# A change to a kernel

A Trainium2 kernel in Tile. Each change is traced through the code before it is run; then its result is given, and at the end why.

## The inputs

From the reference program:

~~~python
D_MODEL = 1024
BATCH = 1
SEQ = 256
DEPTH = 2
CHUNK = 64
N_A_LAYERS = DEPTH // 2
N_B_LAYERS = DEPTH - N_A_LAYERS
A_HEADS = 8
A_HEAD_K = 128
A_HEAD_V = 128
A_QK_WIDTH = A_HEADS * A_HEAD_K
A_V_WIDTH = A_HEADS * A_HEAD_V
A_CONV = 4
A_CONV_WIDTH = 2 * A_QK_WIDTH + A_V_WIDTH
A_IN_WIDTH = 2 * A_QK_WIDTH + 2 * A_V_WIDTH + 2 * A_HEADS
B_HEADS = 16
B_HEAD_DIM = 64
B_WIDTH = B_HEADS * B_HEAD_DIM
LEFT_CHUNKS = 8
BAND = (LEFT_CHUNKS + 1) * CHUNK
REL_CLIP = 256
FFN_DIM = 2816
FFN_CONV = 3
EPS = 1e-6
NEG_INF = -1e30
DEPTH_2 = 1
CTX_LEN = 256
GRID_W = 64
RET_HEADS = 4
RET_DK = 128
RET_DV = 128
RET_CHUNK = 128
RET_W = RET_HEADS * RET_DV
RET_SCALE = RET_DK ** -0.5
ATT_HEADS = 8
ATT_KV_HEADS = 2
ATT_GROUP = ATT_HEADS // ATT_KV_HEADS
ATT_HD = 64
ATT_W = ATT_HEADS * ATT_HD
ATT_SCALE = ATT_HD ** -0.5
Q_BLOCK = 128
MIX_W = RET_W + ATT_W
D_FF = 4 * D_MODEL
ROPE_BASE = 10000.0
RQ_OFF = 0
RK_OFF = RQ_OFF + RET_HEADS * RET_DK
RG_OFF = RV_OFF + RET_W
def setup_inputs(seed=0):
    out = dict(first_inputs(seed))
    for name, value in second_inputs(seed + 1).items():
        if name != "x":
            out[name + "_2"] = value
    return out
def setup_inputs(seed=0):
    import zlib
    import numpy as np
    out = dict(_drawn_inputs(seed))
    spreads = {}
    factors = {'a_out_norm': 4.377,
     'kv_norm': 8.0,
     'b_norm': 8.0,
     'b_rel_bias': 4.945,
     'f_norm': 2.922,
     'f_conv_b': 5.925,
     'final_norm': 2.784,
     'norm1_g_2': 8.0,
     'norm2_g_2': 8.0,
     'ret_gn_g_2': 8.0,
     'q_norm_g_2': 8.0,
     'k_norm_g_2': 8.0,
     'final_norm_g_2': 2.738}
    for name, (base, spread) in spreads.items():
        noise = np.random.default_rng([zlib.crc32(name.encode()), seed]).standard_normal(out[name].shape)
        drawn = base * np.exp(spread * noise) if base else spread * noise
        out[name] = jnp.asarray(drawn.astype(out[name].dtype))
    for name, factor in factors.items():
        out[name] = (out[name] * factor).astype(out[name].dtype)
    return out
~~~

## The kernel

This version passes the check below. Parts that the changes do not touch are left out, as marked.

~~~python
from contextlib import ExitStack, contextmanager
import numpy as np
import concourse.bass as bass
import concourse.tile as tile
from concourse import bacc, mybir
from concourse._compat import with_exitstack
from concourse.bass_utils import run_bass_kernel_spmd
F32 = mybir.dt.float32
F32R = mybir.dt.float32r
AF = mybir.ActivationFunctionType
ALU = mybir.AluOpType
AX = mybir.AxisListType
PSUM = bass.MemoryType.PSUM
S = 256
D = 1024
KD = 8
FF = 2816
KF = 22
FF2 = 4096
EPS = 1e-6
GAINS = ["a_norm", "f_norm0", "f_norm1", "kv_norm", "b_norm", "final_norm",
         "norm1", "norm2", "final2"]
COLS = {}
# ... lines 24 to 30 left out
NPAR = _off
CMAT = ["tri", "suf", "maskM", "maskA"] + [f"lo{1 << i}" for i in range(7)]
def const_mats():
    r = np.arange(128)
    i, j = r[:, None], r[None, :]
    m = {}
    m["tri"] = (i <= j).astype(np.float32)
    m["suf"] = (i > j).astype(np.float32)
    m["maskM"] = np.where(i > j, 0.0, 1e30).astype(np.float32)
    m["maskA"] = np.where(j >= i, 0.0, -1e30).astype(np.float32)
    for e in range(7):
        s = 1 << e
        m[f"lo{s}"] = ((j // s % 2 == 0) & (i // s == j // s + 1)).astype(np.float32)
    return np.ascontiguousarray(np.concatenate([m[n] for n in CMAT], axis=1))
def rope_consts():
# ... lines 46 to 51 left out
    col = np.tile(np.arange(64, dtype=f32), 4)
# ... lines 53 to 59 left out
def dist_consts():
    j = np.arange(256)[:, None]
    i = np.arange(256)[None, :]
    m = [np.maximum(i - j, 0), np.maximum(j - i, 0), i + 256 - j, 256 - i + j]
    a = np.stack(m).astype(np.float32)
    return np.ascontiguousarray(a.reshape(4, 2, 128, 256).transpose(2, 0, 1, 3))
def units(w, c):
    k, n = w.shape
    return np.ascontiguousarray(
        w.reshape(k // 128, 128, n // c, c).transpose(2, 1, 0, 3)).reshape(n // c, 128, k // 128 * c)
def prep(x, a_norm, a_w_in, a_conv, a_A_log, a_dt_bias, a_out_norm, a_w_out, kv_norm, w_kv, b_norm,
         b_w_q, b_rel_bias, b_w_out, f_norm, f_w_up, f_conv, f_conv_b, f_w_down, final_norm, c_2,
         ctx_2, c_ctx_2, w_mod_2, b_mod_2, norm1_g_2, norm2_g_2, w_in_2, w_out_2, ret_log_rate_2,
         ret_gn_g_2, q_norm_g_2, k_norm_g_2, w_ff1_2, w_ff2_2, final_norm_g_2):
    def col(v):
        v = np.asarray(v)
        return v.reshape(-1, 128).T
    def bc(v):
        return np.broadcast_to(np.asarray(v).reshape(1, -1), (128, np.asarray(v).size))
    def t8(v):
        return np.ascontiguousarray(v.reshape(S, KD, 128).transpose(2, 1, 0))
# ... lines 81 to 84 left out
    ba_sgn[0:8] = -1.0
    parts = [col(a_norm[0]), col(f_norm[0]), col(f_norm[1]), col(kv_norm), col(b_norm[0]),
             col(final_norm), col(norm1_g_2[0]), col(norm2_g_2[0]), col(final_norm_g_2),
             col(a_conv[0]), col(f_conv[0]), col(f_conv[1]), col(f_conv_b[0]), col(f_conv_b[1]),
# ... lines 89 to 122 left out
    d["w_mod"] = np.ascontiguousarray(w_mod_2[0].T).reshape(48, 128, D)
    d["cb"] = np.ascontiguousarray(bc(c_2[0]))
    d["ccb"] = np.ascontiguousarray(bc(c_ctx_2))
    w = w_in_2[0]
# ... lines 127 to 138 left out
def tile_kernel(ctx: ExitStack, tc: tile.TileContext, I: dict, out: bass.AP, dbg=None, stop=None):
    nc = tc.nc
    dbg = dbg or {}
    V, A, T, G = nc.vector, nc.scalar, nc.tensor, nc.gpsimd
# ... lines 143 to 145 left out
    def after(i, j):
        tc.add_manual_dep(i.ins, j.ins.name, mybir.DependencyInfo(
            mybir.DependencyClass.NoSync, mybir.DependencyReason.DATA), reason="order")
    def act(out, in_, func, **kw):
        def chain(i):
            if state["last"] is not None:
                tc.add_manual_dep(i.ins, state["last"].name, mybir.DependencyInfo(
                    mybir.DependencyClass.NoSync, mybir.DependencyReason.DATA), reason="table sets")
            state["last"] = i.ins
        name = tables.get(func)
        if name and name != state["set"]:
            chain(A.preload_act_table_set(name))
            state["set"] = name
        i = A.activation(out, in_, func, **kw)
        if name:
            chain(i)
        return i
    def dump(name, ap):
        if name in dbg:
            nc.sync.dma_start(out=dbg[name], in_=ap)
    cst = ctx.enter_context(tc.tile_pool(name="cst", bufs=1))
    rawp = ctx.enter_context(tc.tile_pool(name="rawp", bufs=3))
    hip = ctx.enter_context(tc.tile_pool(name="hip", bufs=3))
    lop = ctx.enter_context(tc.tile_pool(name="lop", bufs=3))
    hp = ctx.enter_context(tc.tile_pool(name="hp", bufs=1))
    tp = ctx.enter_context(tc.tile_pool(name="tp", bufs=2))
    cur = {}
    @contextmanager
    def psum(name, mm, **roles):
        with tc.tile_pool(name=name, bufs=1, space=PSUM) as p:
            before = {k: cur.get(k) for k in ("p", "mm", "roles")}
            cur.update(p=p, mm=mm, roles=roles)
            yield
            cur.update(before)
    def axp(shape, name="ax"):
        for tag, (bufs, names) in cur["roles"].items():
            if name in names:
                return cur["p"].tile(shape, F32, name=name, tag=tag, bufs=bufs)
        raise KeyError(name)
    def mmp(name="mm"):
        return cur["p"].tile([128, 2, S], F32, name=name, tag="mm", bufs=cur["mm"])
    par = cst.tile([128, NPAR], F32, name="par", tag="par")
    nc.sync.dma_start(out=par, in_=I["par"])
    h = hp.tile([128, KD, S], F32, name="h", tag="h")
    for p in range(4):
        nc.sync.dma_start(out=h[:, 2 * p:2 * p + 2, :], in_=I["xT"][:, 2 * p:2 * p + 2, :])
    def pc(name, i=0, n=1):
        o = COLS[name][0] + i
        return par[:, o:o + n]
    def gain(name, k):
        return pc("gains", GAINS.index(name) * 8 + k)
    ones = cst.tile([128, 128], F32, name="ones", tag="ones")
    G.memset(ones, 1.0)
    epst = cst.tile([128, 1], F32, name="epst", tag="epst")
    G.memset(epst, EPS)
    modp = ctx.enter_context(tc.tile_pool(name="modp", bufs=1))
    mod = modp.tile([128, 48], F32, name="mod", tag="mod")
    modc = modp.tile([128, 16], F32, name="modc", tag="modc")
    ident = modp.tile([128, 128], F32, name="ident", tag="ident")
    nc.sync.dma_start(out=ident, in_=I["ident"])
    mcp = modp.tile([128, 2, 16], F32, name="mcp", tag="mcp")
    def bc_mid(ap, n):
        return ap.unsqueeze(1).to_broadcast([ap.shape[0], n, ap.shape[1]])
    def wload(src, kt, c, parts=1):
        raw = rawp.tile([128, kt, c], F32, name="raw", tag="raw")
        hi = hip.tile([128, kt, c], F32R, name="whi", tag="whi")
        lo = lop.tile([128, kt, c], F32R, name="wlo", tag="wlo")
        for i in range(parts):
            ks = slice(i * kt // parts, (i + 1) * kt // parts)
            cur["wdma"] = nc.sync.dma_start(out=raw[:, ks], in_=src.rearrange("p (k c) -> p k c", k=kt)[:, ks])
            A.copy(hi[:, ks], raw[:, ks])
            V.tensor_tensor(out=lo[:, ks], in0=raw[:, ks], in1=hi[:, ks], op=ALU.subtract)
        return hi, lo
    def mm3(ps, lh, ll, rh, rl, first, last):
        T.matmul(ps, lh, rh, start=first, stop=False)
        T.matmul(ps, lh, rl, start=False, stop=False)
        T.matmul(ps, ll, rh, start=False, stop=last)
    def proj_T(w, x, kt=KD, c=256):
        (wh, wl), (xh, xl) = w, x
        ps = mmp()
        for j in range(c // 128):
            for k in range(kt):
                cs = slice(j * 128, j * 128 + 128)
                mm3(ps[:, j, :], wh[:, k, cs], wl[:, k, cs], xh[:, k, :], xl[:, k, :],
                    k == 0, k == kt - 1)
        return ps
    def proj_N(w, x):
        (wh, wl), (xh, xl) = w, x
        ps = mmp()
        for t in range(2):
            ts = slice(t * 128, t * 128 + 128)
            for k in range(KD):
                T.matmul(ps[:, t, :], xh[:, k, ts], wh[:, k, :], start=k == 0, stop=False)
                T.matmul(ps[:, t, :], xh[:, k, ts], wl[:, k, :], start=False, stop=False)
                T.matmul(ps[:, t, :], xl[:, k, ts], wh[:, k, :], start=False, stop=k == KD - 1)
        return ps
    def sumsq_add(acc, src_pair, first):
        sq = tp.tile([128, 2, S], F32, name="sq", tag="sq")
        if first:
            act(acc, src_pair, AF.Square)
        else:
            act(sq, src_pair, AF.Square)
            V.tensor_tensor(out=acc, in0=acc, in1=sq, op=ALU.add)
    def rstd_of(ps, n, shape, tag="rstd", bufs=1):
        y = tp.tile(shape, F32, name="ry", tag="ry" + tag, bufs=bufs)
        act(y, ps, AF.Ln, bias=epst, scale=1.0 / n)
        act(y, y, AF.Exp, scale=-0.5)
        t = tp.tile(shape, F32, name="rt", tag="rt" + tag, bufs=bufs)
        act(t, y, AF.Square)
        V.scalar_tensor_tensor(out=t, in0=ps, scalar=n * EPS, in1=t, op0=ALU.add, op1=ALU.mult)
        V.tensor_scalar(out=t, in0=t, scalar1=-0.5 / n, scalar2=1.5, op0=ALU.mult, op1=ALU.add)
        V.tensor_tensor(out=t, in0=t, in1=y, op=ALU.mult)
        return t
    def rstd_fin(acc):
        ps = axp([128, S])
        T.matmul(ps, ones, acc[:, 0, :], start=True, stop=False)
        T.matmul(ps, ones, acc[:, 1, :], start=False, stop=True)
        return rstd_of(ps, D, [128, S])
    def sumsq(src):
        acc = tp.tile([128, 2, S], F32, name="acc", tag="acc", bufs=1)
        for p in range(4):
            sumsq_add(acc, src[:, 2 * p:2 * p + 2, :], p == 0)
        return acc
    xgp = ctx.enter_context(tc.tile_pool(name="xgp", bufs=1))
    def xg_tiles():
        return (xgp.tile([128, KD, S], F32R, name="xgh", tag="xgh"),
                xgp.tile([128, KD, S], F32R, name="xgl", tag="xgl"))
    def split_gain(xg, src, gname, u):
        for k in (2 * u, 2 * u + 1):
            act(xg[0][:, k, :], src[:, k, :], AF.Identity, scale=gain(gname, k))
            V.scalar_tensor_tensor(out=xg[1][:, k, :], in0=src[:, k, :], scalar=gain(gname, k),
                                   in1=xg[0][:, k, :], op0=ALU.mult, op1=ALU.subtract)
    def times_rstd(ps, rstd):
        u = tp.tile([128, 2, S], F32, name="un", tag="xn")
        V.tensor_tensor(out=u, in0=ps, in1=bc_mid(rstd, 2), op=ALU.mult)
        return u
    def split_mod(pool, src, rstd, gm, sh, names=("xh", "xl")):
        xh, xl = (pool.tile([128, KD, S], F32R, name=n, tag=n, bufs=1) for n in names)
        for k in range(KD):
            xn = tp.tile([128, S], F32, name="xm", tag="xn")
            V.scalar_tensor_tensor(out=xn, in0=src[:, k, :], scalar=gm[:, k:k + 1], in1=rstd,
                                   op0=ALU.mult, op1=ALU.mult)
            act(xh[:, k, :], xn, AF.Identity, bias=sh[:, k:k + 1])
            V.scalar_tensor_tensor(out=xl[:, k, :], in0=xn, scalar=sh[:, k:k + 1], in1=xh[:, k, :],
                                   op0=ALU.add, op1=ALU.subtract)
        return xh, xl
    def split_norm(pool, src, rstd, gname, sfx=""):
        xh = pool.tile([128, KD, S], F32R, name="xh", tag="xh" + sfx, bufs=1)
        xl = pool.tile([128, KD, S], F32R, name="xl", tag="xl" + sfx, bufs=1)
        for p in range(4):
            xn = tp.tile([128, 2, S], F32, name="xn", tag="xn")
# ... lines 297 to 304 left out
    def residual(h, u, ps, gate):
        hs = h[:, 2 * u:2 * u + 2, :]
        if gate is None and ps[0] is ps[1]:
            V.tensor_tensor(out=hs, in0=hs, in1=ps[0], op=ALU.add)
        else:
            for j in range(2):
                k = 2 * u + j
                V.scalar_tensor_tensor(out=h[:, k, :], in0=ps[j][:, j, :],
                                       scalar=1.0 if gate is None else gate[:, k:k + 1],
                                       in1=h[:, k, :], op0=ALU.mult, op1=ALU.add)
    def out_residual(wname, x, h, gate=None, nxt=None):
        xg = xg_tiles() if nxt else None
        acc = tp.tile([128, 2, S], F32, name="acc", tag="acc", bufs=1)
        for u in range(4):
            ps = proj_T(wload(I[wname][u], KD, 256), x)
            residual(h, u, [ps] * 2, gate)
            if nxt:
                split_gain(xg, h, nxt, u)
            sumsq_add(acc, h[:, 2 * u:2 * u + 2, :], u == 0)
        return h, acc, xg
    def delta(h):
        with psum("psd", 3, a=(1, ("ax", "rp", "kk", "kp", "kq", "vp", "ss")), z=(2, ("zp", "up", "sp", "wp")),
                  p=(2, ("pp", "xp", "vn", "op"))), \
                tc.tile_pool(name="ph0", bufs=1) as ph, tc.tile_pool(name="ph0b", bufs=2) as pb:
            cm = ph.tile([128, len(CMAT), 128], F32, name="cm", tag="cm")
            nc.sync.dma_start(out=cm, in_=I["cm"].rearrange("p (n c) -> p n c", c=128))
            wba = ph.tile([128, KD, 16], F32, name="wba", tag="P00")
            nc.sync.dma_start(out=wba, in_=I["w_ba"].rearrange("p (k c) -> p k c", k=KD))
            M = {n: cm[:, i, :] for i, n in enumerate(CMAT)}
            epsq = ph.tile([128, 1], F32, name="epsq", tag="epsq")
            G.memset(epsq, EPS * EPS * 128)
            xg = xg_tiles()
            for u in range(4):
                split_gain(xg, h, "a_norm", u)
            w0 = wload(I["w_a"][0], KD, 256, parts=4)
            rstd = rstd_fin(sumsq(h))
            wbh = ph.tile([128, KD, 16], F32R, name="wbh", tag="P01")
            wbl = ph.tile([128, KD, 16], F32R, name="wbl", tag="P10")
# ... lines 343 to 345 left out
            for k in range(KD):
                mm3(ps, wbh[:, k, :], wbl[:, k, :], xg[0][:, k, :], xg[1][:, k, :], k == 0, k == KD - 1)
            bar = ph.tile([16, S], F32, name="bar", tag="P11")
            V.tensor_tensor(out=bar, in0=ps, in1=rstd[0:16, :], op=ALU.mult)
            act(bar, bar, AF.Identity, bias=pc("ba_bias")[0:16, :], scale=pc("ba_sgn")[0:16, :])
            ps = axp([128, 2, 16])
            for c in range(2):
                T.transpose(ps[:, c, :], bar[:, c * 128:c * 128 + 128], ident[0:16, 0:16])
            sm = [128, 2, 16]
            zt = ph.tile(sm, F32, name="zt", tag="zt")
            V.tensor_copy(zt, ps)
            e = ph.tile(sm, F32, name="spe", tag="spe")
            u1 = ph.tile(sm, F32, name="spu", tag="spu")
            cr = ph.tile(sm, F32, name="spc", tag="spc")
# ... lines 360 to 369 left out
            beta = ph.tile([128, 2, 8], F32, name="beta", tag="beta")
            act(beta, e[:, :, 0:8], AF.Exp, scale=-1.0)
            al = ph.tile([128, 8], F32, name="al", tag="al")
            act(al, pc("A_log", 0, 8), AF.Exp)
            g = ph.tile([128, 2, 8], F32, name="g", tag="g")
# ... lines 375 to 383 left out
            gc = ph.tile([128, 2, 8], F32, name="gc", tag="gc")
            V.tensor_copy(gc, ps[:, :, 0:8])
            esuf = ph.tile([128, 8], F32, name="esuf", tag="esuf")
            act(esuf, ps[:, 0, 8:16], AF.Exp)
            nbe = ph.tile([128, 8], F32, name="nbe", tag="nbe")
# ... lines 389 to 394 left out
            gcr = ph.tile([8, S], F32, name="gcr", tag="X00")
            V.tensor_copy(gcr, ps)
            def conv4(ps, j0):
                y = pb.tile([128, 2, S], F32, name="cv", tag="cv")
                for j in range(2):
                    ch = j0 + j
                    act(y[:, j, :], ps[:, j, :], AF.Identity, scale=pc("a_conv", 72 + ch))
                    for s in range(1, 4):
                        V.scalar_tensor_tensor(out=y[:, j, s:], in0=ps[:, j, :S - s],
                                               scalar=pc("a_conv", (3 - s) * 24 + ch),
                                               in1=y[:, j, s:], op0=ALU.mult, op1=ALU.add)
                return y
            kT = ph.tile([128, 8, S], F32, name="kT", tag="kT")
            qT = ph.tile([128, 8, S], F32, name="qT", tag="qT")
            kv4 = [128, 4, 128]
            ke0 = ph.tile([128, 8, 128], F32, name="ke0", tag="ke0")
            kb1 = ph.tile([128, 8, 128], F32, name="kb1", tag="kb1")
            bv = ph.tile([128, 2, 8, 128], F32, name="bv", tag="bv")
            Mt, Pt, at = {}, {}, {}
            er = ph.tile([128, 8, 128], F32, name="er", tag="er")
            def grp(ap, c, hg):
                return ap[:, hg * 4:hg * 4 + 4, c * 128:c * 128 + 128]
            for hg in range(2):
                for c in range(2):
# ... lines 419 to 422 left out
                    a = ph.tile(kv4, F32, name="at", tag=f"at{c}{hg}")
                    m = ph.tile(kv4, F32, name="M", tag=f"M{c}{hg}")
# ... lines 425 to 431 left out
                    if c == 1:
                        act(er[:, hg * 4:hg * 4 + 4, :], rp, AF.Exp)
                    at[c, hg], Mt[c, hg] = a, m
            x = split_norm(ph, h, rstd, "a_norm")
            for u in range(4):
                w = wload(I["w_a"][u], KD, 256) if u else w0
                un = times_rstd(proj_T(w, xg), rstd)
                act(kT[:, 2 * u:2 * u + 2, :], conv4(un, 8 + 2 * u), AF.Silu)
            for u in range(4):
                ks = kT[:, 2 * u:2 * u + 2, :]
                sq = tp.tile([128, 2, S], F32, name="ksq", tag="sq")
                act(sq, ks, AF.Square)
                ps2 = axp([128, 2, S], "zp" if u % 2 else "pp")
                T.matmul(ps2, ones, sq, start=True, stop=True)
                r = tp.tile([128, 2, S], F32, name="kr", tag="xn")
# ... lines 447 to 462 left out
            for hg in range(2):
                for c in range(2):
# ... lines 465 to 467 left out
                    for hh in range(4):
                        hd = hg * 4 + hh
                        if c == 0:
                            act(ke0[:, hd, :], kp[:, hh, :], AF.Identity, scale=esuf[:, hd:hd + 1])
                        else:
                            act(kb1[:, hd, :], kp[:, hh, :], AF.Identity, scale=nbe[:, hd:hd + 1])
            mbuf = [xgp.tile([128, 4, 4, 128], F32, name="mbuf", tag=t) for t in ("xgh", "xgl")]
            nm = 0
            Xt = {}
            for key in Mt:
                X = ph.tile(kv4, F32, name="X", tag=f"X{key[0]}{key[1]}")
                V.tensor_tensor(out=X, in0=Mt[key], in1=bc_mid(M["lo1"], 4), op=ALU.mult)
                V.tensor_tensor(out=X, in0=bc_mid(ident, 4), in1=X, op=ALU.subtract)
                P = ph.tile(kv4, F32, name="P", tag=f"P{key[0]}{key[1]}")
                V.transpose(out=P, in_=X)
                Xt[key], Pt[key] = X, P
            for s in (2, 4, 8, 16, 32, 64):
                for key in Mt:
# ... lines 486 to 492 left out
                    z = tp.tile(kv4, F32, name="Z", tag="xn")
# ... lines 494 to 499 left out
                    if s < 64:
                        Xn = X
                        if s < 32:
                            V.transpose(out=Xn, in_=Pn)
                        else:
                            xp = axp(kv4, "xp")
                            for hh in range(4):
# ... lines 507 to 514 left out
            for hg in range(2):
                for c in range(2):
                    kq = axp(kv4, "kq")
                    for hh in range(4):
                        cs = slice(c * 128, c * 128 + 128)
                        T.matmul(kq[:, hh, :], kT[:, hg * 4 + hh, cs], qT[:, hg * 4 + hh, cs],
                                 start=True, stop=True)
                    V.tensor_tensor(out=at[c, hg], in0=kq, in1=at[c, hg], op=ALU.mult)
                V.tensor_tensor(out=er[:, hg * 4:hg * 4 + 4, :], in0=er[:, hg * 4:hg * 4 + 4, :],
                                in1=grp(qT, 1, hg), op=ALU.mult)
            for u in range(4):
# ... lines 526 to 533 left out
                for j in range(2):
                    for c in range(2):
                        hd = 2 * u + j
                        act(bv[:, c, hd, :], vp[:, c, j, :], AF.Identity,
                                     scale=beta[:, c, hd:hd + 1])
            for hg in range(2):
                H = [hg * 4 + hh for hh in range(4)]
# ... lines 541 to 543 left out
                u0 = ph.tile(kv4, F32, name="u0", tag=f"X0{hg}")
# ... lines 545 to 548 left out
                s1 = ph.tile(kv4, F32, name="s1", tag=f"X1{hg}")
# ... lines 550 to 553 left out
                wt = ph.tile(kv4, F32, name="wt", tag=f"M0{hg}")
# ... lines 555 to 559 left out
                vn = ph.tile(kv4, F32, name="vn", tag=f"M1{hg}")
                A.copy(vn, vp)
                for c in range(2):
                    op = axp(kv4, "op")
                    for hh in range(4):
                        if c == 0:
                            T.matmul(op[:, hh, :], u0[:, hh, :], at[0, hg][:, hh, :], start=True, stop=True)
                        else:
                            T.matmul(op[:, hh, :], s1[:, hh, :], er[:, H[hh], :], start=True, stop=False)
                            T.matmul(op[:, hh, :], vn[:, hh, :], at[1, hg][:, hh, :], start=False, stop=True)
                    act(at[c, hg], op, AF.Copy)
            zs = ph.tile([128, 8, S], F32, name="zs", tag="kT")
            def gates(u):
                ps = proj_T(wload(I["w_a"][12 + u], KD, 256), x)
                act(zs[:, 2 * u:2 * u + 2, :], ps, AF.Silu)
            gates(0)
            gates(1)
            for hg in range(2):
                for c in range(2):
                    o = at[c, hg]
                    qs = tp.tile(kv4, F32, name="qsq", tag="sq")
                    act(qs, grp(qT, c, hg), AF.Square, scale=EPS ** 0.5 * 128)
                    sq = tp.tile(kv4, F32, name="osq", tag="sq")
                    act(sq, o, AF.Square)
                    ss = axp(kv4, "sp" if c else "op")
                    T.matmul(ss, ones, sq, start=True, stop=False)
                    T.matmul(ss, ones, qs, start=False, stop=True)
                    r = tp.tile(kv4, F32, name="orr", tag="xn")
# ... lines 588 to 592 left out
            yh = ph.tile([128, KD, S], F32R, name="yh", tag="xh")
            yl = ph.tile([128, KD, S], F32R, name="yl", tag="xl")
            for hg in range(2):
                for c in range(2):
                    r = at[c, hg]
                    V.scalar_tensor_tensor(out=r, in0=r, scalar=pc("a_on"), in1=grp(zs, c, hg),
                                           op0=ALU.mult, op1=ALU.mult)
# ... lines 600 to 604 left out
    def conv_ffn(h, acc, xg, l, nxt, also, also_up):
        with psum(f"psf{l}", 6, a=(1, ("ax",))), \
                tc.tile_pool(name=f"pf{l}", bufs=1) as ph, tc.tile_pool(name=f"pf{l}b", bufs=2) as pb:
            rstd = rstd_fin(acc)
            x = split_norm(ph, h, rstd, f"f_norm{l}")
            hh_ = ph.tile([128, KF, S], F32R, name="hidh", tag="hidh")
            hl_ = ph.tile([128, KF, S], F32R, name="hidl", tag="hidl")
            for c in range(KF):
                ps = proj_T(wload(I[f"w_up{l}"][c], KD, 256), xg if c < 3 else x)
                if c < 3:
                    ps = times_rstd(ps, rstd)
                y = pb.tile([128, 2, S], F32, name="fy", tag="fy")
                for j in range(2):
                    ch = j * KF + c
                    act(y[:, j, :], ps[:, j, :], AF.Identity, scale=pc(f"f_conv{l}", 88 + ch),
                                 bias=pc(f"f_b{l}", ch))
                    for s in range(1, 3):
                        V.scalar_tensor_tensor(out=y[:, j, s:], in0=ps[:, j, :S - s],
                                               scalar=pc(f"f_conv{l}", (2 - s) * 44 + ch),
                                               in1=y[:, j, s:], op0=ALU.mult, op1=ALU.add)
                sg = pb.tile([128, S], F32, name="fsg", tag="fsg")
                act(sg, y[:, 0, :], AF.Silu)
                E = V
                E.tensor_tensor(out=sg, in0=sg, in1=y[:, 1, :], op=ALU.mult)
                cur["at"] = A.copy(hh_[:, c, :], sg)
                E.tensor_tensor(out=hl_[:, c, :], in0=sg, in1=hh_[:, c, :], op=ALU.subtract)
                also_up(c)
            return down(f"w_dn{l}", 11, (hh_, hl_), h, nxt=nxt, also=also and (lambda i: also(ph, i)))
    def down(wname, kt, x, h, gate=None, nxt=None, also=None):
        xg = xg_tiles() if nxt else None
        acc = tp.tile([128, 2, S], F32, name="acc", tag="acc", bufs=1)
        xh, xl = x
        for u in range(4):
            pj = [mmp()] * 2 if u else [mmp(), mmp()]
            for i in range(4):
                j, b = (i // 2, i % 2) if u else (i % 2, i // 2)
                wh, wl = wload(I[wname][2 * (2 * u + j) + b], kt, 128)
                if also:
# ... lines 643 to 649 left out
            if nxt:
                split_gain(xg, h, nxt, u)
            sumsq_add(acc, h[:, 2 * u:2 * u + 2, :], u == 0)
        return h, acc, xg
    def chunk_attention(h, acc, xg):
        with psum("psa", 3, s=(2, ("sp",)), p=(2, ("pp",)), o=(1, ("op", "ax"))), \
                tc.tile_pool(name="pa", bufs=1) as ph, tc.tile_pool(name="pab", bufs=2) as pb:
            rstd = rstd_fin(acc)
            rcol = ph.tile([128, 2], F32, name="rcol", tag="rcol")
            rps = axp([128, 2])
            for t in range(2):
                T.matmul(rps[:, t:t + 1], rstd[0:1, 128 * t:128 * t + 128], ones[0:1, 0:1],
                         start=True, stop=True)
            V.tensor_copy(rcol, rps)
            xq = split_norm(ph, h, rstd, "b_norm", "q")
            kT = ph.tile([128, 8, S], F32, name="kT1", tag="kT1")
            qT = ph.tile([128, 8, S], F32, name="qT1", tag="qT1")
            vt = ph.tile([128, 2, D], F32, name="vt", tag="vt")
            oh = ph.tile([128, KD, S], F32R, name="oh", tag="oh")
            ol = ph.tile([128, KD, S], F32R, name="ol", tag="ol")
            def project_k(u):
                ps = proj_T(wload(I["w_k"][u], KD, 256), xg)
                cur["at"] = V.tensor_tensor(out=kT[:, 2 * u:2 * u + 2, :], in0=ps, in1=bc_mid(rstd, 2),
                                            op=ALU.mult)
            def project(u):
                ps = proj_T(wload(I["w_q"][u], KD, 256), xq)
                cur["at"] = A.copy(qT[:, 2 * u:2 * u + 2, :], ps)
                bg(1)
                ps = proj_N(wload(I["w_v"][u], KD, 256), xg)
                for t in range(2):
                    cur["at"] = act(vt[:, t, 256 * u:256 * u + 256], ps[:, t, :], AF.Identity,
                                    scale=rcol[:, t:t + 1])
            def heads(cn):
                rb = pb.tile([128, 2, 384], F32, name="rb", tag="rb")
                nc.sync.dma_start(out=rb, in_=I["rb"][:, 2 * cn:2 * cn + 2, :])
                pts = []
                for e in range(2):
                    pr = slice(64 * e, 64 * e + 64)
                    sp = axp([128, 384], "sp")
                    T.matmul(sp[:, 0:128], qT[pr, cn, 0:128], kT[pr, cn, 0:128], start=True, stop=True)
                    T.matmul(sp[:, 128:384], qT[pr, cn, 128:256], kT[pr, cn, :], start=True, stop=True)
                    s = pb.tile([128, 384], F32, name="s", tag="s", bufs=4)
                    V.scalar_tensor_tensor(out=s, in0=sp, scalar=0.125, in1=rb[:, e, :],
                                           op0=ALU.mult, op1=ALU.add)
                    mx = pb.tile([128, 2], F32, name="mx", tag="mx", bufs=4)
                    V.tensor_reduce(out=mx[:, 0:1], in_=s[:, 0:128], axis=AX.X, op=ALU.max)
                    V.tensor_reduce(out=mx[:, 1:2], in_=s[:, 128:384], axis=AX.X, op=ALU.max)
                    V.tensor_scalar(out=mx, in0=mx, scalar1=-1.0, scalar2=None, op0=ALU.mult)
                    sm = pb.tile([128, 2], F32, name="sm", tag="sm", bufs=4)
                    act(s[:, 0:128], s[:, 0:128], AF.Exp, bias=mx[:, 0:1], accum_out=sm[:, 0:1])
                    act(s[:, 128:384], s[:, 128:384], AF.Exp, bias=mx[:, 1:2],
                                 accum_out=sm[:, 1:2])
                    V.reciprocal(sm, sm)
                    dg = pb.tile([128, 2, 128], F32, name="dg", tag="dg", bufs=3)
                    for t in range(2):
                        V.tensor_scalar(out=dg[:, t, :], in0=ident, scalar1=sm[:, t:t + 1], scalar2=None,
                                        op0=ALU.mult)
                    pp = axp([128, 384], "pp")
                    T.matmul(pp[:, 0:128], s[:, 0:128], dg[:, 0, :], start=True, stop=True)
                    T.matmul(pp[:, 128:256], s[:, 128:256], dg[:, 1, :], start=True, stop=True)
                    T.matmul(pp[:, 256:384], s[:, 256:384], dg[:, 1, :], start=True, stop=True)
                    pt = pb.tile([128, 384], F32, name="pt", tag=f"pt{e}")
                    A.copy(pt, pp)
                    pts.append(pt)
                op = axp([128, S], "op")
                for e in range(2):
                    pr = slice(64 * e, 64 * e + 64)
                    vc = slice(cn * 128 + 64 * e, cn * 128 + 64 * e + 64)
                    T.matmul(op[pr, 0:128], vt[:, 0, vc], pts[e][:, 0:128], start=True, stop=True)
                    T.matmul(op[pr, 128:256], vt[:, 0, vc], pts[e][:, 128:256], start=True, stop=False)
                    T.matmul(op[pr, 128:256], vt[:, 1, vc], pts[e][:, 256:384], start=False, stop=True)
                cur["at"] = A.copy(oh[:, cn, :], op)
                V.tensor_tensor(out=ol[:, cn, :], in0=op, in1=oh[:, cn, :], op=ALU.subtract)
            for u in range(4):
                project_k(u)
                bg(1)
            project(0)
            bg(1)
            for u in range(4):
                if u < 3:
                    project(u + 1)
                    bg(1)
                heads(2 * u)
                bg(1 + (u == 3))
                heads(2 * u + 1)
            return out_residual("w_bo", (oh, ol), h, nxt="f_norm1")
    def modulation(pool, order):
        cb = {}
        for n in ("c", "cc"):
            if n == "c" or min(order) < 16:
                cb[n] = pool.tile([128, D], F32, name=n + "b", tag=n + "b")
                nc.sync.dma_start(out=cb[n], in_=I[n + "b"])
                act(cb[n], cb[n], AF.Silu)
        for j in order:
            raw = pool.tile([128, D], F32, name="mraw", tag="mraw", bufs=2 if "cc" in cb else 3)
            after(nc.sync.dma_start(out=raw, in_=I["w_mod"][j]), cur["at"])
            for i in range(2 if j < 16 else 0):
                cs = slice(512 * i, 512 * i + 512)
                junk = tp.tile([128, 512], F32, name="junk", tag="sq")
                V.scalar_tensor_tensor(out=junk, in0=raw[:, cs], scalar=1.0, in1=cb["cc"][:, cs],
                                       op0=ALU.mult, op1=ALU.mult, accum_out=mcp[:, i, j:j + 1])
            G.tensor_tensor(out=raw, in0=raw, in1=cb["c"], op=ALU.mult)
            yield
            after(A.activation(raw, raw, AF.Identity, accum_out=mod[:, j:j + 1]), cur["at"])
    def mod_end():
        V.tensor_tensor(out=modc, in0=mcp[:, 0, :], in1=mcp[:, 1, :], op=ALU.add)
        V.tensor_tensor(out=modc, in0=modc, in1=pc("b_mod", 0, 16), op=ALU.add)
        V.tensor_tensor(out=mod, in0=mod, in1=pc("b_mod", 0, 48), op=ALU.add)
    def bg(n):
        for _ in range(n):
            next(cur["bg"], None)
    def mod_gain(pool, gname, m, i):
        gm = pool.tile([128, 8], F32, name="gm", tag="gm" + gname + str(i))
        o = GAINS.index(gname) * 8
        V.scalar_tensor_tensor(out=gm, in0=m[:, 8 * i:8 * i + 8], scalar=1.0, in1=pc("gains", o, 8),
                               op0=ALU.add, op1=ALU.mult)
        return gm
    cx = {}
    def context_split(ph):
        cT = ph.tile([128, KD, S], F32, name="cT", tag="xh")
        nc.sync.dma_start(out=cT, in_=I["ctxT"])
        acc = ph.tile([128, 2, S], F32, name="cacc", tag="cacc")
        for p in range(4):
            sumsq_add(acc, cT[:, 2 * p:2 * p + 2, :], p == 0)
        cx["x"] = split_mod(xgp, cT, rstd_fin(acc), mod_gain(ph, "norm1", modc, 1), modc, names=("xgh", "xgl"))
    def context(ph):
        cx["kT"] = ph.tile([128, 4, S], F32, name="ckT", tag="ckT")
        cx["v"] = ph.tile([128, 2, 512], F32, name="cv", tag="ckv")
        cx["kall"] = ph.tile([128, 512], F32, name="kall", tag="kall")
        cx["vall"] = ph.tile([128, 4, 128], F32, name="vall", tag="vall")
    def tok_transpose(dst, src, n, name="tt"):
        ps = axp([128, n, S], name)
        for j in range(n):
            for t in range(2):
                T.transpose(ps[:, j, t * 128:t * 128 + 128], src[:, t, j * 128:j * 128 + 128], ident)
        A.copy(dst, ps)
    def head_rstd(pool, ps, n, tag):
        sq = tp.tile([128, 2, n * 64], F32, name="hsq", tag="sq")
        act(sq, ps, AF.Square)
        ss = pool.tile([128, 2, n], F32, name="hss", tag="hss" + tag)
        V.tensor_reduce(out=ss, in_=sq.rearrange("p t (n d) -> p t n d", d=64), axis=AX.X, op=ALU.add)
        return rstd_of(ss, 64, [128, 2, n], "h" + tag)
    def rope(pool, ps, cos, sin, n, d, r=None):
# ... lines 793 to 795 left out
        if r is not None:
            xr = tp.tile(shp, F32, name="xr", tag="xn")
            V.tensor_tensor(out=xr, in0=x, in1=r.unsqueeze(3).to_broadcast(shp), op=ALU.mult)
            x = xr
        o = pool.tile([128, 2, n * d], F32, name="rot", tag="rot", bufs=2)
        o4 = o.rearrange("p t (n d) -> p t n d", d=d)
        V.tensor_tensor(out=o4, in0=x, in1=cos.unsqueeze(2).to_broadcast(shp), op=ALU.mult)
        b = tp.tile(shp, F32, name="rb", tag="sq")
# ... lines 804 to 810 left out
    def second(h, acc):
        with tc.tile_pool(name="pt", bufs=1) as ph, tc.tile_pool(name="ptb", bufs=2) as pb, \
                psum("pst", 2, t=(1, ("tt", "ax")), s=(2, ("sp", "rs")), p=(2, ("pp", "ro", "rt")),
                     o=(1, ("op",))):
            rp = ph.tile([128, 2, 384], F32, name="rope", tag="rope")
# ... lines 816 to 820 left out
            acc = tp.tile([128, 2, S], F32, name="acc", tag="acc", bufs=1)
# ... lines 822 to 826 left out
            dump("x2", h)
            x = split_mod(ph, h, rstd_fin(acc), mod_gain(ph, "norm1", mod, 1), mod)
            for u in range(2):
                ps = proj_N(wload(I["w_in2"][2 + u], KD, 256), cx["x"])
                k = pb.tile([128, 2, 256], F32, name="ck", tag="rot")
# ... lines 832 to 839 left out
            kc = pb.tile([128, 2, 2, 64], F32, name="kc", tag="rot")
# ... lines 841 to 846 left out
            qtab = ph.tile([128, 2, 2, 64], F32, name="qtab", tag="qtab")
            ktab = ph.tile([128, 2, 2, 64], F32, name="ktab", tag="ktab")
# ... lines 849 to 854 left out
            ds = ph.tile([128, 4, 2, S], F32, name="ds", tag="ds")
            nc.sync.dma_start(out=ds, in_=I["dist"])
            lg = ph.tile([128, 8], F32, name="lg", tag="lg")
            y = ph.tile([128, 8], F32, name="lgy", tag="lgy")
            u1 = ph.tile([128, 8], F32, name="lgu", tag="lgu")
# ... lines 860 to 867 left out
            lns = ph.tile([128, 1], F32, name="lns", tag="lns")
            G.memset(lns, float(np.log(128.0 ** -0.5)))
            rqT = ph.tile([128, 4, S], F32, name="rqT", tag="rqT")
            rkT = ph.tile([128, 4, S], F32, name="rkT", tag="rkT")
            rv = ph.tile([128, 2, 512], F32, name="rv", tag="rv")
            sg = ph.tile([128, 2, 512], F32, name="sg", tag="sg")
            aqT = ph.tile([128, 4, S], F32, name="aqT", tag="aqT")
            oh = xgp.tile([128, KD, S], F32R, name="oh", tag="xgh")
            ol = xgp.tile([128, KD, S], F32R, name="ol", tag="xgl")
            c2 = [128, 2, S]
            def ret_qk(u):
                ps = proj_N(wload(I["w_in2"][u], KD, 256), x)
                o = rope(pb, ps, rcos, rsin, 2, 128)
                dst = rkT if u >= 2 else rqT
                tok_transpose(dst[:, 2 * (u % 2):2 * (u % 2) + 2, :], o, 2)
            def ret_v(u):
                ps = proj_N(wload(I["w_in2"][4 + u], KD, 256), x)
                A.copy(rv[:, :, 256 * u:256 * u + 256], ps)
            def ret_gate(u):
                ps = proj_N(wload(I["w_in2"][6 + u], KD, 256), x)
                act(sg[:, :, 256 * u:256 * u + 256], ps, AF.Silu)
            def att_kv():
                ps = proj_N(wload(I["w_in2"][10], KD, 256), x)
                A.copy(cx["vall"][:, 2:4, :], ps[:, :, 128:256])
                r = head_rstd(ph, ps[:, :, 0:128], 2, "k")
                o = rope(pb, ps[:, :, 0:128], ktab[:, 0], ktab[:, 1], 2, 64, r)
                tok_transpose(cx["kall"][:, 256:512].unsqueeze(1), o, 1)
            def att_q(u):
                ps = proj_N(wload(I["w_in2"][8 + u], KD, 256), x)
                r = head_rstd(ph, ps, 4, "q")
                o = rope(pb, ps, qtab[:, 0], qtab[:, 1], 4, 64, r)
                tok_transpose(aqT[:, 2 * u:2 * u + 2, :], o, 2)
            def retention(hd):
                gf, gb = lg[:, hd:hd + 1], lg[:, 4 + hd:5 + hd]
                gl = pb.tile(c2, F32, name="gl", tag="gl", bufs=1)
                gx = pb.tile(c2, F32, name="gx", tag="gx", bufs=1)
                gt = pb.tile(c2, F32, name="gt", tag="gt", bufs=1)
                act(gt, ds[:, 1], AF.Identity, scale=gb)
                V.scalar_tensor_tensor(out=gl, in0=ds[:, 0], scalar=gf, in1=gt, op0=ALU.mult, op1=ALU.add)
                act(gl, gl, AF.Exp, bias=lns)
# ... lines 908 to 911 left out
                gt = pb.tile(c2, F32, name="gt", tag="gt", bufs=1)
# ... lines 913 to 915 left out
                sT = pb.tile([128, 4, S], F32, name="sT", tag="sT", bufs=1)
# ... lines 917 to 924 left out
                for t in range(2):
                    for j in range(4):
                        vv = cx["v"][:, j, vc] if j < 2 else rv[:, j - 2, vc]
                        T.matmul(ro[:, t, :], sT[:, j, 128 * t:128 * t + 128], vv,
                                 start=j == 0, stop=j == 3)
                mu = pb.tile([128, 2], F32, name="mu", tag="mu")
                V.tensor_reduce(out=mu, in_=ro, axis=AX.X, op=ALU.add)
                V.tensor_scalar(out=mu, in0=mu, scalar1=-1.0 / 128, scalar2=None, op0=ALU.mult)
                oc = pb.tile([128, 2, 128], F32, name="oc", tag="oc")
                os_ = pb.tile([128, 2, 128], F32, name="os", tag="os", bufs=1)
                va = pb.tile([128, 2], F32, name="va", tag="va")
                for t in range(2):
                    act(oc[:, t, :], ro[:, t, :], AF.Identity, bias=mu[:, t:t + 1])
                    act(os_[:, t, :], oc[:, t, :], AF.Square, accum_out=va[:, t:t + 1])
                r = rstd_of(va, 128, [128, 2], "g", bufs=2)
                for t in range(2):
# ... lines 941 to 943 left out
                for t in range(2):
                    T.transpose(rt[:, 128 * t:128 * t + 128], oc[:, t, :], ident)
                act(oh[:, hd, :], rt, AF.Identity, scale=pc("gn", hd))
                V.scalar_tensor_tensor(out=ol[:, hd, :], in0=rt, scalar=pc("gn", hd), in1=oh[:, hd, :],
                                       op0=ALU.mult, op1=ALU.subtract)
            def attention(pr):
                op = axp([128, S], "op")
                for t in range(2):
                    pts = []
                    for e in range(2):
# ... lines 954 to 957 left out
                        mx = pb.tile([128, 1], F32, name="mx2", tag="mx2", bufs=4)
                        V.tensor_reduce(out=mx, in_=sp, axis=AX.X, op=ALU.max)
                        V.tensor_scalar(out=mx, in0=mx, scalar1=-0.125, scalar2=None, op0=ALU.mult)
                        s = pb.tile([128, 512], F32, name="s2", tag="s2", bufs=3)
                        sm = pb.tile([128, 1], F32, name="sm2", tag="sm2", bufs=4)
                        act(s, sp, AF.Exp, bias=mx, scale=0.125, accum_out=sm)
                        V.reciprocal(sm, sm)
                        dg = pb.tile([128, 128], F32, name="dg2", tag="dg2", bufs=3)
                        V.tensor_scalar(out=dg, in0=ident, scalar1=sm, scalar2=None, op0=ALU.mult)
                        pp = axp([128, 4, 128], "pp")
                        for j in range(4):
                            T.matmul(pp[:, j, :], s[:, 128 * j:128 * j + 128], dg, start=True, stop=True)
                        pt = pb.tile([128, 4, 128], F32, name="pt2", tag=f"pt2{e}")
                        A.copy(pt, pp)
                        pts.append(pt)
                    for j in range(4):
                        for e in range(2):
# ... lines 975 to 990 left out
            retention(2)
            att_q(0)
            retention(3)
            attention(0)
            att_q(1)
            attention(1)
            attention(2)
            attention(3)
            return out_residual("w_o2", (oh, ol), h, mod[:, 16:24])
    def mlp(h, acc):
        with psum("psm2", 6, a=(1, ("ax",))), tc.tile_pool(name="pm", bufs=1) as ph:
            x = split_mod(ph, h, rstd_fin(acc), mod_gain(ph, "norm2", mod, 4), mod[:, 24:32])
            hh_ = ph.tile([128, 32, S], F32R, name="hidh", tag="hidh")
            hl_ = ph.tile([128, 32, S], F32R, name="hidl", tag="hidl")
            for u in range(16):
                ps = proj_T(wload(I["w_f1"][u], KD, 256), x)
                us = slice(2 * u, 2 * u + 2)
                r = tp.tile([128, 2, S], F32, name="rl", tag="sq")
                act(r, ps, AF.Relu)
                act(r, r, AF.Square)
                A.copy(hh_[:, us, :], r)
                V.tensor_tensor(out=hl_[:, us, :], in0=r, in1=hh_[:, us, :], op=ALU.subtract)
            h, acc, _ = down("w_f2", 16, (hh_, hl_), h, mod[:, 40:48])
            dump("x4", h)
            rstd = rstd_fin(acc)
            for k in range(KD):
                V.scalar_tensor_tensor(out=h[:, k, :], in0=h[:, k, :], scalar=gain("final2", k), in1=rstd,
                                       op0=ALU.mult, op1=ALU.mult)
                if k % 2:
                    nc.sync.dma_start(out=out[:, k - 1:k + 1, :], in_=h[:, k - 1:k + 1, :])
    def check(name):
        if stop == name:
            raise Stop
    try:
        h, acc, xg = delta(h)
        dump("h0", h)
        check("l0")
        with tc.tile_pool(name="macc", bufs=1) as mp:
            cur["bg"] = modulation(mp, range(16, 34))
            h, acc, xg = conv_ffn(h, acc, xg, 0, "kv_norm", None, lambda i: bg(i < 19))
        dump("h1", h)
        check("f0")
        with tc.tile_pool(name="macc2", bufs=1) as mp:
            cur["bg"] = modulation(mp, range(0, 16))
            h, acc, xg = chunk_attention(h, acc, xg)
        dump("h2", h)
        check("l1")
        with tc.tile_pool(name="macc3", bufs=1) as mp:
            cur["bg"] = modulation(mp, range(34, 48))
            h, acc, _ = conv_ffn(h, acc, xg, 1, None,
                                 lambda ph, i: (mod_end(), context_split(ph)) if i == 6 else None,
                                 lambda i: bg(i < 15))
        dump("h3", h)
        dump("mod", mod)
        dump("modc", modc)
        check("f1")
        h, acc, _ = second(h, acc)
        dump("x3", h)
        check("s")
        mlp(h, acc)
    except Stop:
        pass
def build(d, out_shape, dbg=None, stop=None):
    nc = bacc.Bacc("TRN2", target_bir_lowering=False, num_devices=1)
    I = {k: nc.dram_tensor(k, v.shape, mybir.dt.from_np(v.dtype), kind="ExternalInput").ap()
         for k, v in d.items()}
    o = nc.dram_tensor("out_0_dram", out_shape, F32, kind="ExternalOutput").ap()
    O = {k: nc.dram_tensor("dbg_" + k, s, F32, kind="ExternalOutput").ap() for k, s in (dbg or {}).items()}
    with tile.TileContext(nc) as tc:
        tile_kernel(tc, I, o, dbg=O, stop=stop)
    return nc
def kernel(**inputs):
    d = prep(**{k: np.asarray(v) for k, v in inputs.items()})
    nc = build(d, (128, KD, S))
    r = run_bass_kernel_spmd(nc, [d], core_ids=[0])
    o = r.results[0]["out_0_dram"]
    return np.ascontiguousarray(o.transpose(2, 1, 0)).reshape(1, S, D)
~~~

## The check

Each version is built for the chip and then run in the instruction-level simulator with its race detector on. The run must end, and the outputs must be finite and agree with the reference within bounds. A version can fail by a data race, a semaphore race, a deadlock, NaN or inf, wrong values, a read of memory that it has not written, or a refusal by the build. The simulator fills memory that was never written with NaN and refuses most reads of bytes that still belong to an earlier tile. Tile gives a tile its slot at its first write; tiles of one tag take their slots in the order in which the code first writes them, while other ready work may be reordered; a deadlock over slots is found when the kernel is built. The race detector takes semaphore waits and drains, with what follows from them, as order. Queue order serves between TensorE's matmuls and transposes, except in the row-tile case below; on another engine it does not order a compute instruction's write after an earlier compute instruction's read, whatever the distance. It also counts as data races, when nothing orders them, two engines on one PSUM bank and 32-partition quadrant, reads included; two matmuls from different row tiles of one tiling mode into one bank and quadrant; and two Pool instructions in which different Q7 cores both read or both write the same 16 partitions, the cores being counted from each operand's start partition. A wait on an engine's compute instruction covers its earlier compute instructions. Most reads of SBUF or PSUM bytes last written under another tensor's name are refused, padding included.

## Change 1, to the kernel above

~~~diff
--- before.py
+++ after.py
@@ -688,7 +688,7 @@
                     sp = axp([128, 384], "sp")
                     T.matmul(sp[:, 0:128], qT[pr, cn, 0:128], kT[pr, cn, 0:128], start=True, stop=True)
                     T.matmul(sp[:, 128:384], qT[pr, cn, 128:256], kT[pr, cn, :], start=True, stop=True)
-                    s = pb.tile([128, 384], F32, name="s", tag="s", bufs=4)
+                    s = pb.tile([128, 384], F32, name="s", tag="s", bufs=3)
                     V.scalar_tensor_tensor(out=s, in0=sp, scalar=0.125, in1=rb[:, e, :],
                                            op0=ALU.mult, op1=ALU.add)
                     mx = pb.tile([128, 2], F32, name="mx", tag="mx", bufs=4)
@@ -700,7 +700,7 @@
                     act(s[:, 128:384], s[:, 128:384], AF.Exp, bias=mx[:, 1:2],
                                  accum_out=sm[:, 1:2])
                     V.reciprocal(sm, sm)
-                    dg = pb.tile([128, 2, 128], F32, name="dg", tag="dg", bufs=3)
+                    dg = pb.tile([128, 2, 128], F32, name="dg", tag="dg", bufs=2)
                     for t in range(2):
                         V.tensor_scalar(out=dg[:, t, :], in0=ident, scalar1=sm[:, t:t + 1], scalar2=None,
                                         op0=ALU.mult)
@@ -730,18 +730,21 @@
                     project(u + 1)
                     bg(1)
                 heads(2 * u)
-                bg(1 + (u == 3))
+                bg(1 + 2 * (u == 3))
                 heads(2 * u + 1)
             return out_residual("w_bo", (oh, ol), h, nxt="f_norm1")
     def modulation(pool, order):
+        def total(raw, j):
+            after(A.activation(raw, raw, AF.Identity, accum_out=mod[:, j:j + 1]), cur["at"])
         cb = {}
         for n in ("c", "cc"):
             if n == "c" or min(order) < 16:
                 cb[n] = pool.tile([128, D], F32, name=n + "b", tag=n + "b")
                 nc.sync.dma_start(out=cb[n], in_=I[n + "b"])
                 act(cb[n], cb[n], AF.Silu)
+        ready = []
         for j in order:
-            raw = pool.tile([128, D], F32, name="mraw", tag="mraw", bufs=2 if "cc" in cb else 3)
+            raw = pool.tile([128, D], F32, name="mraw", tag="mraw", bufs=3)
             after(nc.sync.dma_start(out=raw, in_=I["w_mod"][j]), cur["at"])
             for i in range(2 if j < 16 else 0):
                 cs = slice(512 * i, 512 * i + 512)
@@ -749,8 +752,12 @@
                 V.scalar_tensor_tensor(out=junk, in0=raw[:, cs], scalar=1.0, in1=cb["cc"][:, cs],
                                        op0=ALU.mult, op1=ALU.mult, accum_out=mcp[:, i, j:j + 1])
             G.tensor_tensor(out=raw, in0=raw, in1=cb["c"], op=ALU.mult)
+            ready.append((raw, j))
             yield
-            after(A.activation(raw, raw, AF.Identity, accum_out=mod[:, j:j + 1]), cur["at"])
+            if len(ready) == 2:
+                total(*ready.pop(0))
+        yield
+        total(*ready.pop(0))
     def mod_end():
         V.tensor_tensor(out=modc, in0=mcp[:, 0, :], in1=mcp[:, 1, :], op=ALU.add)
         V.tensor_tensor(out=modc, in0=modc, in1=pc("b_mod", 0, 16), op=ALU.add)
@@ -1027,7 +1034,7 @@
         check("l0")
         with tc.tile_pool(name="macc", bufs=1) as mp:
             cur["bg"] = modulation(mp, range(16, 34))
-            h, acc, xg = conv_ffn(h, acc, xg, 0, "kv_norm", None, lambda i: bg(i < 19))
+            h, acc, xg = conv_ffn(h, acc, xg, 0, "kv_norm", None, lambda i: bg(i < 20))
         dump("h1", h)
         check("f0")
         with tc.tile_pool(name="macc2", bufs=1) as mp:
@@ -1039,7 +1046,7 @@
             cur["bg"] = modulation(mp, range(34, 48))
             h, acc, _ = conv_ffn(h, acc, xg, 1, None,
                                  lambda ph, i: (mod_end(), context_split(ph)) if i == 6 else None,
-                                 lambda i: bg(i < 15))
+                                 lambda i: bg(i < 16))
         dump("h3", h)
         dump("mod", mod)
         dump("modc", modc)
~~~

### Trace

1. Hunks in order.
 - `s` in `heads`: `bufs=4` becomes `bufs=3`, tag "s" of pool "pab", 1536 bytes per slot.
 - `dg` in `heads`: `bufs=3` becomes `bufs=2`, tag "dg", 1024 bytes per slot.
 - Loop of `chunk_attention`: `bg(1 + (u == 3))` becomes `bg(1 + 2 * (u == 3))`.
 - `modulation`: the activation moves into `total(raw, j)`. `mraw` always has 3 slots of 4096 bytes. A list `ready` holds back the activation by one more step. A `yield` and a last `total` follow the loop.
 - First `conv_ffn`: `bg(i < 19)` becomes `bg(i < 20)`.
 - Second `conv_ffn`: `bg(i < 15)` becomes `bg(i < 16)`.

2. The generator by hand, for `range(16, 34)`, 18 items numbered 0 to 17. Call 1 loads item 0, multiplies it on Pool, appends and yields. Call 2 finds `len(ready) == 1`, emits no activation, and loads item 1. Call 3 finds two entries, runs `total` of item 0, and loads item 2. Call 10 runs `total` of item 7 and loads item 9. Call 18 runs `total` of item 15 and loads item 17. Call 19 runs `total` of item 16, the loop ends, and the generator yields. Call 20 runs `total` of item 17 and ends; `next(cur["bg"], None)` absorbs the end. So n items need n + 2 calls.

3. Is every column of `mod` written?
 - First `conv_ffn`: `for c in range(KF)` gives c = 0 to 21, and `i < 20` is true for 20 of them. 18 + 2 = 20.
 - Third phase, `range(34, 48)`: 14 items need 16, and `i < 16` gives 16.
 - `chunk_attention`: four `project_k(u)` with `bg(1)` give 4. `project(0)` has one inside and one after it, 6 in all. For u = 0, 1, 2 there is one inside `project`, one after it and one between the heads, so 15. At u = 3 the new expression gives 3, so 18. 16 items need 18. The old count was 17 for 16 + 1, which agrees.
 All 48 accumulations are emitted, and `mcp` gets its columns when an item is loaded, as before.

4. Does a reader of `mod` come before a late activation? `mod_end()` runs from `also` inside `down`, which is called after the `c` loop of the second `conv_ffn`. The last `total` of that phase comes at c = 15, and those of the other phases come earlier. How `also` is called inside `down` is partly left out, but `down` begins after the loop. The line `return down(...)` closes it: `mod_end` traces later, and Tile gives the read-after-write wait from ACT to VectorE.

5. Slots of `mraw`. Item k takes the slot of item k - 3. Item 3 is loaded in call 4, and `total` of item 0 was traced in call 3. Item 17 is loaded in call 18, and item 14 was totalled in call 17. With two activations outstanding, items k - 2 and k - 1, plus the new item, three tiles are live at once when item k is loaded. Since `total` of item k - 2 precedes item k within the same call, at most two others are still to be read, in fact only item k - 1 has no reader traced yet. So three slots are enough, and no release depends on an instruction traced after the load that wants it.

6. Could the manual edges close a cycle with those slots? `after(i, j)` makes the new instruction follow `cur["at"]`, which is always one traced earlier: `cur["at"] = A.copy(hh_[:, c, :], sg)` comes before `also_up(c)`, and `project_k` sets it before the first `bg(1)` of its phase. `total` reads `cur["at"]` when called, so it names an earlier instruction too. Edges and slot waits all point backwards in the trace, so there is no cycle.

7. In-place data of `raw`. VectorE reads `raw` (for j < 16), Pool writes `raw` in place, ACT reads and writes it with `accum_out=mod[:, j:j + 1]`, and the DMA of a later item overwrites the slot. `ready.append((raw, j))` keeps tile and column together and `pop(0)` takes the older. Each crossing is a tile access that Tile orders by semaphores. The Pool operands are SBUF and start at partition 0 over all 128, so each Q7 core keeps its own 16 partitions. No operand changed its engine.

8. Slots of `s` and `dg`. The tile `s` of head n + 3 waits for the last `pp` matmul of head n to have read `s`. `dg` of head n + 2 waits for the `pp` matmuls of head n. Those matmuls need `pp` (2 slots), freed by `A.copy(pt, pp)`. `pt0` and `pt1` have two slots each, freed by the `op` matmuls of `cn`. At head 2 (cn = 1, e = 0), `dg` waits for head 0, whose `pp` matmuls are traced earlier and need only head 0's own `s`, `dg` and `pp`. At the last, head 15, `dg` waits on head 13 and `s` on head 12. Tiles of a tag are first written in code order, so a later head cannot take an earlier head's slot. Less overlap results, but no deadlock. The write by VectorE after TensorE's read is a cross-engine hazard that Tile guards with a wait.

9. Space in `chunk_attention`, bytes per partition. Here the total is close.
 - `rawp`, `hip`, `lop`: 3 × 3 × 8192 = 73728. `h`: 8192. `xgp`: 16384. `modp`: 192 + 64 + 512 + 128 = 896.
 - `tp`: "sq" 4096, "xn" 4096, "acc" 2048, the two rstd tags 2048, small ones about 256: 12544.
 - `cst`: `ones` 512, `epst` 32 and `par`. `NPAR` is left out; the printed names suggest about 720 columns, near 2880 bytes.
 - "macc2": `cb` 4096, `ccb` 4096, `mraw` 12288: 20480.
 - "pa": xh and xl 16384, `kT1`, `qT1`, `vt`, `oh`, `ol` 40960, `rcol` 32: 57376.
 - "pab": `rb` 6144, `s` 4608, `dg` 2048, `pt` 6144, `mx` and `sm` 256: 19200.
 The sum is about 212224. The Trainium skill's SBUF page gives 224 KiB less 16 KiB of scratch, about 208 KiB. The estimate leaves some 600 bytes. The net growth is 4096 - 1536 - 1024 = 1536. Without the two cuts the sum would pass the limit, and with them it fits, as far as the hidden `NPAR` allows.

10. Other phases. "macc" and "macc3" had 3 slots already, since `cb` there holds no "cc"; their size stays. `junk` in tag "sq" is used as before. PSUM pools and matmul flags are untouched. The last `total` in each phase is traced before its `macc` pool closes, so no access to `raw` outlives the pool.

11. Weighing. The call counts, the slots and the order all close. The riskiest new access is the late `total(*ready.pop(0))` after the loop, which the third call of `bg(1 + 2 * (u == 3))` and the bounds 20 and 16 reach. The remaining doubt is the space in `chunk_attention`, where a small hidden tile could lead to a refusal. The forecast is that the version passes.

Verdict before the run: it passes the check (chance of passing: 90 in 100).

### Result

The version passed the check.

## Why change 1 passed

A near version read memory that it had not written, or went out of bounds:

~~~text
RuntimeError: Attempt to read data for sbuf tensor mod_87 (id: 10) accessed memory that's partially uninitialized
~~~

From that version to this one:

~~~diff
--- before.py
+++ after.py
@@ -731,5 +731,5 @@
                     bg(1)
                 heads(2 * u)
-                bg(1 + (u == 3))
+                bg(1 + 2 * (u == 3))
                 heads(2 * u + 1)
             return out_residual("w_bo", (oh, ol), h, nxt="f_norm1")
@@ -1035,5 +1035,5 @@
         with tc.tile_pool(name="macc", bufs=1) as mp:
             cur["bg"] = modulation(mp, range(16, 34))
-            h, acc, xg = conv_ffn(h, acc, xg, 0, "kv_norm", None, lambda i: bg(i < 19))
+            h, acc, xg = conv_ffn(h, acc, xg, 0, "kv_norm", None, lambda i: bg(i < 20))
         dump("h1", h)
         check("f0")
@@ -1047,5 +1047,5 @@
             h, acc, _ = conv_ffn(h, acc, xg, 1, None,
                                  lambda ph, i: (mod_end(), context_split(ph)) if i == 6 else None,
-                                 lambda i: bg(i < 15))
+                                 lambda i: bg(i < 16))
         dump("h3", h)
         dump("mod", mod)
~~~

Deferring each accumulation by one more step makes `modulation` need two calls more than it has items: the loop yields once per item, the added `yield` costs one more, and the last `total(*ready.pop(0))` runs only on the call after that. The easiest break is a `bg` budget left at n + 1.

In the near version `i < 19` gives 19 calls for 18 items, `1 + (u == 3)` gives 17 for 16, and `i < 15` gives 15 for 14. Each generator stops at the trailing `yield`, so columns 33, 15 and 47 of `mod` are never written. The reader is likely `V.tensor_tensor(out=mod, in0=mod, ...)` in `mod_end`, the first printed instruction that reads `mod` after the last of those calls. The message names `mod_87` and calls it "partially uninitialized", which fits three missing columns out of 48, but it does not name the instruction.

This version's 20, 18 and 16 calls reach the last `total` in each phase. Three `mraw` slots suffice because item k - 3 was totalled one call before item k is loaded. The deciding rule comes from the code (one resume per `next`) and from the check: a read of unwritten memory fails.

On a chip. No chip run of this version is shown, and a pass in the simulator leaves that open.

The trace in hindsight. The forecast was right. Step 3 decided it: 18, 16 and 14 items against 20, 18 and 16 calls, all correct on a recount, as is the old 17 for `chunk_attention`. Step 5 has false words: "With two activations outstanding, items k - 2 and k - 1"; when item k is loaded, `total` of k - 2 has already been traced, so one is outstanding, which the step's own end says. That end's "no reader traced yet" holds only for the activation, since the Pool multiply that reads item k - 1 is already traced. The slot result stands. Step 9 recounts to 212224, but rests on a guessed `NPAR`; the pass settles that space sufficed, not the roughly 600 bytes. Step 4 named the left-out lines of `down` and rested on the code order instead.

To carry over. When a change defers work inside a generator that is advanced a fixed number of times, count the resumes needed to reach the last deferred write and compare them with every caller's budget. Then find the first reader that takes the whole tile.
